# A change to a kernel

A Trainium2 kernel in raw Bass for eight cores. Each change is traced through the code before it is run; then its result is given, and at the end why.

## The inputs

From the reference program:

~~~python
D_MODEL = 1024
BATCH = 8
SEQ = 2048
DEPTH = 4
N_MIXERS = 2
N_CONV_LAYERS = (DEPTH + 1) // 2
N_SG_LAYERS = DEPTH // 2
CONV_WIDTH = 3
CONV_GROUPS = 16
SG_WIDTH = D_MODEL
SG_GROUPS = 8
SG_GROUP_DIM = SG_WIDTH // SG_GROUPS
CHUNK = 128
D_FF = int(-(-(8 * D_MODEL // 3) // 256) * 256) if (8 * D_MODEL) % 3 == 0 else ((8 * D_MODEL // 3) // 256 + 1) * 256
PLE_DIM = 256
RMS_EPS = 1e-6
LN_EPS = 1e-5
kernel_name = "hybrid_shortconv_gmlp_trunk"
def setup_inputs(seed: int = 0) -> dict:
    key = jax.random.key(seed)
    ks = jax.random.split(key, 24)
    f32 = jnp.float32
    D = D_MODEL
    def nrm(k, shape, scale):
        return jax.random.normal(k, shape, f32) * scale
    def gain(k, shape):
        return 1.0 + 0.02 * jax.random.normal(k, shape, f32)
    causal = np.tril(np.ones((CHUNK, CHUNK), dtype=np.float32))
    return {
        "x": nrm(ks[0], (BATCH, SEQ, D), 1.0),
        "p": nrm(ks[1], (DEPTH, BATCH, SEQ, PLE_DIM), 1.0),
        "mix_norm": gain(ks[2], (DEPTH, D)),
        "conv_w_in": nrm(ks[3], (N_CONV_LAYERS, D, 3 * D), D ** -0.5),
        "conv_w": nrm(ks[4], (N_CONV_LAYERS, CONV_WIDTH, D), CONV_WIDTH ** -0.5),
        "conv_w_out": nrm(ks[5], (N_CONV_LAYERS, D, D), D ** -0.5),
        "sg_w_in": nrm(ks[6], (N_SG_LAYERS, D, 2 * SG_WIDTH), D ** -0.5),
        "sg_v_gain": gain(ks[7], (N_SG_LAYERS, SG_WIDTH)),
        "sg_v_bias": nrm(ks[8], (N_SG_LAYERS, SG_WIDTH), 0.02),
        "sg_w_spatial": nrm(ks[9], (N_SG_LAYERS, SG_GROUPS, CHUNK, CHUNK), 0.5 * CHUNK ** -0.5) * causal,
        "sg_b_spatial": gain(ks[10], (N_SG_LAYERS, SG_GROUPS, CHUNK)),
        "sg_w_out": nrm(ks[11], (N_SG_LAYERS, SG_WIDTH, D), SG_WIDTH ** -0.5),
        "ffn_norm": gain(ks[12], (DEPTH, D)),
        "ffn_w_gate": nrm(ks[13], (DEPTH, D, D_FF), D ** -0.5),
        "ffn_w_up": nrm(ks[14], (DEPTH, D, D_FF), D ** -0.5),
        "ffn_w_down": nrm(ks[15], (DEPTH, D_FF, D), D_FF ** -0.5),
        "ple_norm": gain(ks[16], (DEPTH, D)),
        "ple_w_gate": nrm(ks[17], (DEPTH, D, D), D ** -0.5),
        "ple_w_proj": nrm(ks[18], (DEPTH, PLE_DIM, D), 0.5 * PLE_DIM ** -0.5),
        "final_norm": gain(ks[19], (D,)),
    }
~~~

## The kernel

This version passes the check below. Parts that the changes do not touch are left out, as marked.

~~~python
from contextlib import ExitStack
import numpy as np
import concourse.bass as bass
import concourse.mybir as mybir
from concourse.bass_utils import run_bass_kernel_spmd
F32 = mybir.dt.float32
BF16 = mybir.dt.bfloat16
ALU = mybir.AluOpType
AF = mybir.ActivationFunctionType
D = 1024
KC = 8
DFF = 2816
FP = 11
PLE = 256
DEPTH = 4
# ... lines 16 to 19 left out
TB = 1024
NB = SEQ // TB
TT = 512
# ... lines 23 to 29 left out
NS = 168
NSTG = 4
STG_EL = 1024
SLOT_EL = 2048
HALF = 5 * SLOT_EL
NOUT = 9
GU_ORDER = tuple((m, p) for p, m in (
# ... lines 37 to 43 stand in the diff
PLE_APPLY_AT = {0: (0, 1, 2), 2: (3,), 3: (4,), 4: (5,), 5: (6,), 6: (7,)}
PRESUM = {"ffn": (("bank", 8), ("sbuf", 6)), "ple": (("bank", 6), ("bank", 6)),
          "mix": (("bank", 8), (None, 0)), "fin": (("bank", 8), (None, 0))}
STATS_AT = {"ffn": {9: ((0, "sum"),)},
            "mix": {10: ((0, "sum"),), 12: ((1, 0), (1, 1)), 13: ((1, 2),), 14: ((1, 3),), 15: ((1, 4),)}}
STATS_AT["fin"] = STATS_AT["mix"]
STATS_REST = {"ffn": ("sum", 6, 7), "mix": (5, 6, 7), "fin": (5, 6, 7)}
# ... lines 51 to 58 left out
def at_turn(b, L):
    return L == DEPTH - 1 and b + 1 < NB
class Counts:
# ... lines 62 to 65 left out
    def inc(self, name, *key, by=1):
        n = self.n[name] = self.n.get(name, 0) + by
        assert self.value.setdefault((name,) + key, n) == n, (name, key)
        return self.sems[name], by
    def when(self, name, *key):
        return self.sems[name], self.value.get((name,) + key, 0)
class Dry:
    def then_inc(self, sem, by):
        return self
    def wait_ge(self, sem, value):
        return self
    def matmul(self, *args, **kw):
        return self
    def activation(self, *args, **kw):
        return self
    def tensor_tensor(self, *args, **kw):
        return self
# ... lines 83 to 97 left out
        return self
class Once:
    def __init__(self, eng):
        self.eng = eng
        self.seen = {}
    def wait_ge(self, sem, value):
        if self.seen.get(id(sem), 0) < value:
# ... lines 105 to 111 stand in the diff
def build_program():
    nc = bass.Bass("TRN2", target_bir_lowering=False)
    def din(name, shape):
        return nc.dram_tensor(name, list(shape), F32, kind="ExternalInput").ap()
    xT = din("xT", [D, SEQ])
    pT = din("pT", [DEPTH, PLE, SEQ])
    smalls_d = din("smalls", [128, NS])
# ... lines 119 to 133 left out
    def tl(t):
        return slice(t * TT, (t + 1) * TT)
    with ExitStack() as es:
        def sb(name, shape, dt):
            return es.enter_context(nc.sbuf_tensor(name, list(shape), dt))
        h = sb("h", [128, KC, TB], F32)
        hn = sb("hn", [128, KC, TB], BF16)
        hT = sb("hT", [128, 3, 4, TT], BF16)
        act = sb("act", [128, 2 * FP, TB], BF16)
        aT = sb("aT", [128, 3, FP, TT], BF16)
# ... lines 144 to 146 left out
        p5 = [sb("p5%d" % i, [128, TT], F32) for i in range(2)]
# ... lines 148 to 155 left out
        ps = es.enter_context(nc.psum_tensor("ps", [128, 8, 512], F32))
# ... lines 157 to 186 left out
        def add_conv(b, L):
# ... lines 188 to 191 left out
            def part(name, cp, slot, after):
                off = col[name] + cp * 256
                add_plain(("conv" + name, b, L, cp), wv[:, :, off:off + 256], KC, 256, slot,
                          None if after is None or after[1] < 0 else after)
# ... lines 196 to 277 left out
        def unit_of(use):
            return by_use[use], units[by_use[use]]["off"]
        def landed(use):
            n = by_use[use]
            return "w%d" % units[n]["slot"], n
        def plain_view(use, a, b):
            o = unit_of(use)[1]
            return wbuf[:, o:o + a * b].rearrange("p (a b) -> p a b", a=a)
        def gu_views(b, L, i, m):
            o = unit_of(("gu", b, L, i))[1] + m * 3584
            k1 = wbuf[:, o:o + 1024].rearrange("p (a b) -> p a b", a=4)
            k2 = wbuf[:, o + 1024:o + 2048].rearrange("p (a b) -> p a b", a=4)
            s = [wbuf[:, o + 2048 + n * 512:o + 2560 + n * 512].rearrange("p (a b) -> p a b", a=4) for n in range(3)]
            return {"A11": k1[:, :, 0:128], "A21": k1[:, :, 128:256], "A12": k2[:, :, 0:128],
                    "A22": k2[:, :, 128:256], "S1": s[0], "S2": s[1], "S3": s[2], "S4": k1[:, :, 128:256]}
        def down_views(b, L, q):
            o = unit_of(("down", b, L, q))[1]
            a = wbuf[:, o:o + 5632].rearrange("p (i two c) -> p i two c", two=2, c=256)
# ... lines 296 to 310 stand in the diff
        def gcol(norm):
            return {"mix": C_MIX, "ffn": C_FFN, "ple": C_PLE, "fin": C_FIN}[norm[0]] + \
                (norm[2] * 8 if len(norm) > 2 else 0)
        def after_ple(b, L):
            return ("mix", b, L + 1) if L + 1 < DEPTH else ("fin", b)
        def stat_bank(norm, t):
            return (2, 4)[t] if of_x(norm) and norm[1] > 0 else 6 + t
# ... lines 318 to 321 left out
        def pp_bank(b, L, n):
            return n % (2 if at_turn(b, L) else 3)
# ... lines 324 to 337 left out
        def add_squares(eng, w, at, norm, t, kc):
# ... lines 339 to 344 left out
            eng.tensor_tensor(out=sums[t] if kc == m - 1 else acc, in0=acc, in1=square_of(norm, t, kc)[0],
                              op=ALU.add).then_inc(*at.inc(sem, norm, t, kc))
# ... lines 347 to 350 left out
        def pe_program(pe, at):
            w = Once(pe)
            reader = {}
            def free(bank):
                for key in reader.get(bank, ()):
                    w.wait_ge(*at.when(*key))
            def group(bank, lhs, rhs, n, key, read_by, k_wait=None):
                free(bank)
                for k in range(n):
                    if k_wait is not None:
                        w.wait_ge(*at.when(*k_wait(k)))
                    i = pe.matmul(ps[:, bank, 0:TT], lhs(k), rhs(k), start=(k == 0), stop=(k == n - 1))
                i.then_inc(*at.inc("full", *key))
                reader[bank] = (read_by,)
            def norm_stat(norm, t, term):
                bank = stat_bank(norm, t)
                m = presum(norm, t)[1]
                first = term == ("sum" if m else 0)
                last = term == ("sum" if m == KC else KC - 1)
                if first:
                    free(bank)
                if term == "sum":
                    w.wait_ge(*at.when(acc_sem(norm, t), norm, t, m - 1))
                    src = sums[t]
                else:
                    w.wait_ge(*at.when(*square_by(norm, t, term)))
                    src = square_of(norm, t, term)[0]
                pe.matmul(ps[:, bank, 0:TT], onesD[:], src, start=first, stop=last, skip_group_check=True).then_inc(
                    *at.inc("full", "st", norm, t, "last" if last else term))
                if last:
                    reader[bank] = (("rstd", norm, t) if rstd_in_sbuf(norm, t) else ("hn", norm, t, KC - 1),)
# ... lines 382 to 387 left out
            def hn_mm(use, bank, col, norm, t, key, read_by):
                blk = plain_view(use, KC, 256)
                w.wait_ge(*at.when(*landed(use)))
                group(bank, lambda k: blk[:, k, col * 128:(col + 1) * 128], lambda k: hn[:, k, tl(t)], KC, key, read_by,
                      lambda k: ("hn", norm, t, k))
            def out_proj(b, L, act_key):
                for t in range(2):
                    for dc in range(KC):
                        blk = plain_view(("out", b, L, dc // 2), KC, 256)
                        w.wait_ge(*at.when(*landed(("out", b, L, dc // 2))))
# ... lines 398 to 402 left out
            def conv(b, L):
                def part(name, cc, t):
                    bank = 3 * (cc % 2) + "CXB".index(name)
                    read_by = {"C": ("y2",), "X": ("z",), "B": ("act", "conv")}[name]
                    hn_mm(("conv" + name, b, L, cc // 2), bank, cc % 2, ("mix", b, L), t,
                          ("conv" + name, b, L, cc, t), read_by + (b, L, cc, t))
                if (b, L) == (0, 0):
                    for kc in range(KC):
                        for cc in range(2):
                            if kc == 0:
                                free(3 * cc)
                                w.wait_ge(*at.when(*landed(("convC", b, L, 0))))
                            w.wait_ge(*at.when("hn", ("mix", b, L), 0, kc))
                            i = pe.matmul(ps[:, 3 * cc, 0:TT],
                                          plain_view(("convC", b, L, 0), KC, 256)[:, kc, cc * 128:(cc + 1) * 128],
                                          hn[:, kc, tl(0)], start=(kc == 0), stop=(kc == KC - 1),
                                          skip_group_check=True)
# ... lines 420 to 441 left out
            def sg(b, L):
# ... lines 443 to 446 left out
                def v(tc, cb):
                    csl = slice(tc * 128, (tc + 1) * 128)
                    blks = [plain_view(("v", b, L, cb, kh), 4, 512) for kh in range(2)]
                    for kh in range(2):
                        w.wait_ge(*at.when(*landed(("v", b, L, cb, kh))))
# ... lines 452 to 454 left out
                def mix(tc):
# ... lines 456 to 463 left out
                    for half in range(2):
                        reader[6 + half] = (("act", "mix", b, L, tc, half),)
# ... lines 466 to 472 left out
                for t in range(2):
                    for cp in range(4):
                        for ci in range(2):
                            cc = 2 * cp + ci
                            hn_mm(("u", b, L, cp), 4 + ci, ci, ("mix", b, L), t, ("u", b, L, cc, t),
                                  ("act", "u", b, L, cc, t))
# ... lines 479 to 490 stand in the diff
                n, _ = unit_of(("gu", b, L, 0))
                views = [gu_views(b, L, 0, k) for k in range(2)]
                def mm(m, r, t, kc):
                    bank = 3 * m + r if t == 0 else (2 + 3 * m, 6 + m)[r]
                    if kc == 0:
                        free(bank)
# ... lines 497 to 499 left out
                    w.wait_ge(*at.when("hn", norm, t, kc))
                    i = pe.matmul(ps[:, bank, 0:TT], views[m][("A%d%d" % (r + 1, kc // 4 + 1))][:, kc % 4, :],
                                  hn[:, kc, tl(t)], start=(kc == 0), stop=(kc == KC - 1), skip_group_check=True)
                    if kc == KC - 1:
                        i.then_inc(*at.inc("full", "first", b, L, "gu"[m], "%d%d" % (r + 1, t + 1)))
# ... lines 505 to 523 left out
            def gate_up(b, L):
# ... lines 525 to 527 left out
                for i in range(1, FP):
                    n, _ = unit_of(("gu", b, L, i))
                    views = {m: gu_views(b, L, i, k) for k, m in enumerate("gu")}
                    for m, p in GU_ORDER:
# ... lines 532 to 535 left out
                        if p == "P1":
                            w.wait_ge(*at.when("gcast", n, k0))
                            w.wait_ge(*at.when("hn", norm, 0, 3))
                        elif p == "P5":
                            w.wait_ge(*at.when("s12", n, m, "S1"))
                            w.wait_ge(*at.when("hT", norm, "T1"))
                        elif p == "P6":
                            w.wait_ge(*at.when("seedB", b, L, i, m))
                            w.wait_ge(*at.when("s12", n, m, "S2"))
                            w.wait_ge(*at.when("hT", norm, "T2"))
                        elif p == "P2":
                            w.wait_ge(*at.when("seedB", b, L, i, m))
                            w.wait_ge(*at.when("gcast", n, k0 + 1))
                            w.wait_ge(*at.when("hn", norm, 0, KC - 1))
                        elif p == "P7":
                            w.wait_ge(*at.when("seedC", b, L, i, m))
                            w.wait_ge(*at.when("s34", n, m, "S3"))
                            w.wait_ge(*at.when("hT", norm, "T3"))
                        elif p == "P3":
                            w.wait_ge(*at.when("seedC", b, L, i, m))
                            w.wait_ge(*at.when("s34", n, m, "S4"))
                            w.wait_ge(*at.when("hn", norm, 1, KC - 1))
                        else:
                            w.wait_ge(*at.when("c22", b, L, i, m))
                            w.wait_ge(*at.when("hT", norm, "T4"))
                        product(bank, p, views[m][LHS[p]], HRHS[p], 4, (p, b, L, i, m))
                    quad_readers(b, L, i)
            def down(b, L):
                norm = ("ple", b, L)
                ready = {"P1": lambda k: ("act", "ffn", b, L, k, "11"), "P2": lambda k: ("act", "ffn", b, L, k, "21"),
                         "P3": lambda k: ("act", "ffn", b, L, k, "22"), "P4": lambda k: ("aT", b, L, k, "T4"),
                         "P5": lambda k: ("aT", b, L, k, "T1"), "P6": lambda k: ("aT", b, L, k, "T2"),
                         "P7": lambda k: ("aT", b, L, k, "T3")}
                for q in range(4):
# ... lines 570 to 580 stand in the diff
                        if p in ("P6", "P2"):
                            w.wait_ge(*at.when("seedB", b, L, "down", q))
                        if p in ("P7", "P3"):
                            w.wait_ge(*at.when("seedC", b, L, "down", q))
                        if p == "P3":
                            w.wait_ge(*at.when("s12", n, "S4"))
                        if p == "P4":
# ... lines 588 to 620 stand in the diff
                                norm_stat(("ple", b, L), 1, term)
                        if at_turn(b, L) and 7 <= n <= 10:
                            for kc in range(2 * n - 14, 2 * n - 12):
                                norm_stat(("mix", b + 1, 0), 0, kc)
                        norm_between(norm, t, dc)
                if at_turn(b, L):
                    for kc in range(KC):
                        norm_stat(("mix", b + 1, 0), 1, kc)
# ... lines 629 to 631 left out
            for kc in range(KC):
                norm_stat(("mix", 0, 0), 0, kc)
# ... lines 634 to 642 left out
        def act_program(sc, at):
# ... lines 644 to 657 left out
            def square(norm, t, kc, src, h_key):
                m = presum(norm, t)[1]
                out, slot = square_of(norm, t, kc)
                w.wait_ge(*at.when(*h_key))
# ... lines 662 to 666 left out
                sc.activation(out=out, in_=src[:, kc, tl(t)], func=AF.Square).then_inc(*at.inc("sq", norm, t, kc))
# ... lines 668 to 698 left out
            def norm_between(norm, t, dc, h_key):
# ... lines 700 to 709 left out
                if at_turn(norm[1], DEPTH - 1) and norm[0] == "fin":
                    if n == 5:
                        w.wait_ge(*at.when("full", "down", norm[1], DEPTH - 1, 3, "P3"))
# ... lines 713 to 737 left out
            def conv(b, L):
                j = L // 2
                for cp in range(4):
                    for t in range(2):
                        for ci in range(2):
# ... lines 743 to 753 left out
                            if b > 0 and t == 0:
                                if cc >= 2:
                                    w.wait_ge(*at.when("y2", b, L, cc - 2, 0))
# ... lines 757 to 764 left out
                            sc.activation(out=ps[:, 3 * ci, 0:TT], in_=zb[ci][:, t * TT:(t + 1) * TT], func=AF.Copy,
                                          scale=smalls[:, c0:c0 + 1]).then_inc(*at.inc("tap0", b, L, cc, t))
# ... lines 767 to 794 left out
            def silu(b, L, i, which, bank, *key):
                w.wait_ge(*at.when(*key))
                sc.activation(out=next_tmp("act", "ffn", b, L, i, which), in_=ps[:, bank, 0:TT],
                              func=AF.Silu).then_inc(*at.inc("silu", b, L, i, which))
            def gate_up(b, L):
# ... lines 800 to 806 left out
                for i in range(1, FP):
                    def seed_b(m, c):
                        w.wait_ge(*at.when("full", "P1", b, L, i, m))
# ... lines 810 to 813 left out
                        sc.activation(out=ps[:, c + 1, 0:TT], in_=ps[:, c, 0:TT], func=AF.Copy).then_inc(
                            *at.inc("seedB", b, L, i, m))
                    def p5_of(m, c):
                        w.wait_ge(*at.when("full", "P5", b, L, i, m))
                        if i > 1:
                            w.wait_ge(*at.when("c22", b, L, i - 1, m))
                        sc.activation(out=p5[c // 3][:], in_=ps[:, c + 2, 0:TT], func=AF.Copy).then_inc(
# ... lines 821 to 834 left out
            def down(b, L):
# ... lines 836 to 839 left out
                for q in range(4):
                    base = 3 * (q % 2)
                    w.wait_ge(*at.when("full", "down", b, L, q, "P1"))
                    if q == 0:
                        w.wait_ge(*at.when("silu", b, L, FP - 1, "21"))
                    if q == 1:
                        w.wait_ge(*at.when("act", "ffn", b, L, FP - 1, "21"))
                    if q >= 2:
                        w.wait_ge(*at.when("h", "down", b, L, q - 2, "21"))
                    sc.activation(out=ps[:, base + 1, 0:TT], in_=ps[:, base, 0:TT], func=AF.Copy).then_inc(
                        *at.inc("seedB", b, L, "down", q))
                    if q == 3:
                        square2(2, 0)
                        square2(2, 1)
# ... lines 854 to 867 stand in the diff
            def ple(b, L):
                rstd_of(("ple", b, L), 1)
                for t in range(2):
                    for dc in range(KC):
                        n = t * KC + dc
                        if (0, "sum") in stats_at(after_ple(b, L), n):
                            warm_ln()
                            rstd_of(after_ple(b, L), 0)
                            if at_turn(b, L):
                                rstd_of(("mix", b + 1, 0), 0)
                        w.wait_ge(*at.when("full", "pg", b, L, t, dc))
                        sc.activation(out=next_tmp("hp", "ple", b, L, t, dc), in_=ps[:, G_BANK[n % 3], 0:TT],
                                      func=AF.Sigmoid).then_inc(*at.inc("gate", b, L, t, dc))
                        norm_between(after_ple(b, L), t, dc, lambda tt, kk: ("hp", "ple", b, L, tt, kk))
# ... lines 882 to 895 left out
        def dve_program(v, at):
            w = Once(v)
            outs = [0]
            def apply(norm, t, kcs, src, h_key):
                w.wait_ge(*at.when("rstd", norm, t))
                rstd = rs[:] if rstd_in_sbuf(norm, t) else ps[:, stat_bank(norm, t), 0:TT]
                for kc in kcs:
                    c = gcol(norm) + kc
                    w.wait_ge(*at.when(*h_key(t, kc)))
                    if norm[0] != "fin":
                        v.scalar_tensor_tensor(
                            out=hn[:, kc, tl(t)], in0=src[:, kc, tl(t)], scalar=smalls[:, c:c + 1],
                            in1=rstd, op0=ALU.mult, op1=ALU.mult).then_inc(
                            *at.inc("hn", norm, t, kc))
                    else:
                        o = outs[0]
                        outs[0] += 1
                        if o >= NOUT:
                            w.wait_ge(*at.when("out%d" % (o % NOUT), o - NOUT))
                        v.scalar_tensor_tensor(
                            out=otiles[o % NOUT], in0=src[:, kc, tl(t)], scalar=smalls[:, c:c + 1],
                            in1=rstd, op0=ALU.mult, op1=ALU.mult).then_inc(
                            *at.inc("hn", norm, t, kc))
# ... lines 919 to 929 left out
            def hn_sums(norm, names):
                b11, b12 = hn[:, 0:4, tl(0)], hn[:, 0:4, tl(1)]
                b21, b22 = hn[:, 4:8, tl(0)], hn[:, 4:8, tl(1)]
                for name in names:
                    if name == "T1":
                        w.wait_ge(*at.when("hn", norm, 1, 3))
                        out, in0, in1 = hT[:, 0], b12, b11
                    elif name == "T2":
                        w.wait_ge(*at.when("hn", norm, 1, KC - 1))
                        w.wait_ge(*at.when("hT", norm, "T1"))
# ... lines 940 to 942 left out
                    else:
                        w.wait_ge(*at.when("full", "first", norm[1], norm[2], "u", "22"))
                        w.wait_ge(*at.when("hT", norm, "T3"))
                        out, in0, in1 = b12, b21, hT[:, 1]
                    v.tensor_tensor(out=out, in0=in0, in1=in1, op=ALU.subtract).then_inc(*at.inc("hT", norm, name))
            def gu_sums(b, L, i, m):
                n, _ = unit_of(("gu", b, L, i))
# ... lines 950 to 952 left out
                v.tensor_tensor(out=a["S1"], in0=a["A21"], in1=a["A22"], op=ALU.add).then_inc(
                    *at.inc("s12", n, m, "S1"))
                w.wait_ge(*at.when("s12", n, m, "S1"))
                v.tensor_tensor(out=a["S2"], in0=a["S1"], in1=a["A11"], op=ALU.subtract).then_inc(
# ... lines 957 to 968 left out
            def conv(b, L):
# ... lines 970 to 1007 left out
                src, h_key = (xs, lambda tt, kc: x_key(b, tt, kc)) if L == 0 else (
# ... lines 1009 to 1038 left out
            def sg(b, L):
# ... lines 1040 to 1042 left out
                for g in range(8):
                    o = (g % 4) * 128
                    w.wait_ge(*at.when("full", "wsum", b, L, g // 4))
                    v.scalar_tensor_tensor(
                        out=Rt[:, g * 128:(g + 1) * 128], in0=ps[:, 4 + g // 4, o:o + 128],
                        scalar=smalls[:, vb0 + g:vb0 + g + 1], in1=Rt[:, g * 128:(g + 1) * 128],
                        op0=ALU.mult, op1=ALU.add).then_inc(*at.inc("rtdone", b, L, g))
                def stats_of(tc):
                    pr = tc % 2
                    bank = 2 * (tc % 3)
                    for cb in range(2):
                        w.wait_ge(*at.when("full", "v", b, L, tc, cb))
                        v.bn_stats(out=stats[:, pr, cb, :], in_=ps[:, bank + cb, :]).then_inc(
# ... lines 1056 to 1067 left out
                def mixed(tc):
# ... lines 1069 to 1071 left out
                    for half in range(2):
                        v.tensor_tensor(
# ... lines 1074 to 1076 left out
                            op=ALU.add).then_inc(*at.inc("act", "mix", b, L, tc, half))
                norm = ("mix", b, L)
                h_key = lambda tt, k: ("hp", "ple", b, L - 1, tt, k)
# ... lines 1080 to 1098 left out
            def act_sums(b, L, i, names):
                b11, b12 = act[:, 2 * i, tl(0)], act[:, 2 * i, tl(1)]
                b21, b22 = act[:, 2 * i + 1, tl(0)], act[:, 2 * i + 1, tl(1)]
                for name in names:
# ... lines 1103 to 1108 left out
                    elif name == "T2":
                        w.wait_ge(*at.when("aT", b, L, i, "T1"))
                        out, in0, in1 = aT[:, 1, i, :], b22, aT[:, 0, i, :]
                    else:
                        w.wait_ge(*at.when("act", "ffn", b, L, i, "21"))
                        w.wait_ge(*at.when("aT", b, L, i, "T2"))
                        w.wait_ge(*at.when("aT", b, L, i, "T3"))
                        out, in0, in1 = b12, b21, aT[:, 1, i, :]
                    v.tensor_tensor(out=out, in0=in0, in1=in1, op=ALU.subtract).then_inc(*at.inc("aT", b, L, i, name))
            def down_sums(b, L, q, names):
                n, _ = unit_of(("down", b, L, q))
                a = down_views(b, L, q)
                w.wait_ge(*at.when("cast", n, 5))
                for name in names:
                    if name == "S1":
                        in0, in1, op = a["A21"], a["A22"], ALU.add
                    elif name == "S2":
                        w.wait_ge(*at.when("s12", n, "S1"))
                        in0, in1, op = a["S1"], a["A11"], ALU.subtract
# ... lines 1128 to 1135 stand in the diff
            def gate_up(b, L):
                if b > 0 and L == 0:
                    for o in range(2 * KC - NOUT, 2 * KC):
                        w.wait_ge(*at.when("out%d" % (o % NOUT), o))
                norm = ("ffn", b, L)
                h_key = lambda t, k: ("h", "out", b, L, t, k)
                def mul(i, which, out, bank, name, *key):
                    w.wait_ge(*at.when(name, *key))
                    w.wait_ge(*at.when("silu", b, L, i, which))
                    v.tensor_tensor(out=out, in0=ps[:, bank, 0:TT],
                                    in1=tmp[tmp_of["act", "ffn", b, L, i, which]][:], op=ALU.mult).then_inc(
                        *at.inc("act", "ffn", b, L, i, which))
                apply(norm, 1, range(4), h, h_key)
                mul(0, "11", act[:, 0, tl(0)], 3, "full", "first", b, L, "u", "11")
# ... lines 1150 to 1158 left out
                for i in range(1, FP):
                    def seed_c(m, c):
                        w.wait_ge(*at.when("full", "P6", b, L, i, m))
                        w.wait_ge(*at.when("p5", b, L, i, m))
                        v.tensor_tensor(out=ps[:, c + 2, 0:TT], in0=ps[:, c + 1, 0:TT], in1=p5[c // 3][:],
                                        op=ALU.add).then_inc(*at.inc("seedC", b, L, i, m))
                    def c22(m, c):
                        w.wait_ge(*at.when("full", "P7", b, L, i, m))
# ... lines 1167 to 1170 left out
                        v.tensor_tensor(out=ps[:, 6 + c // 3, 0:TT], in0=ps[:, c + 1, 0:TT], in1=p5[c // 3][:],
                                        op=ALU.add).then_inc(*at.inc("c22", b, L, i, m))
# ... lines 1173 to 1196 left out
            def down(b, L):
                h_key = lambda tt, kc: ("h", "down", b, L, kc // 2, "%d%d" % (kc % 2 + 1, tt + 1))
                for q in range(4):
                    base = 3 * (q % 2)
                    def add(d, t, bank, p):
                        w.wait_ge(*at.when("full", "down", b, L, q, p))
                        v.tensor_tensor(out=h[:, 2 * q + d, tl(t)], in0=ps[:, bank, 0:TT], in1=h[:, 2 * q + d, tl(t)],
                                        op=ALU.add).then_inc(*at.inc("h", "down", b, L, q, "%d%d" % (d + 1, t + 1)))
                    def seed_c():
                        w.wait_ge(*at.when("full", "down", b, L, q, "P6"))
                        w.wait_ge(*at.when("p5", b, L, "down", q))
                        v.tensor_tensor(out=ps[:, base + 2, 0:TT], in0=ps[:, base + 1, 0:TT], in1=p5[q % 2][:],
                                        op=ALU.add).then_inc(*at.inc("seedC", b, L, "down", q))
                        v.tensor_tensor(out=p5[q % 2][:], in0=p5[q % 2][:], in1=h[:, 2 * q + 1, tl(1)],
                                        op=ALU.add).then_inc(*at.inc("x22", b, L, q))
                    def add22():
                        w.wait_ge(*at.when("x22", b, L, q))
                        w.wait_ge(*at.when("full", "down", b, L, q, "P7"))
                        v.tensor_tensor(out=h[:, 2 * q + 1, tl(1)], in0=ps[:, base + 1, 0:TT], in1=p5[q % 2][:],
                                        op=ALU.add).then_inc(*at.inc("h", "down", b, L, q, "22"))
                    def squares(chunks):
                        for t in range(2):
                            for kc in chunks:
                                add_squares(v, w, at, ("ple", b, L), t, kc)
                    if q < 3:
                        seed_c()
                        if q > 0:
                            squares((1,) if q == 1 else (2, 3))
                        add(0, 0, base, "P2")
# ... lines 1226 to 1243 stand in the diff
                h_down = lambda tt, kc: ("h", "down", b, L, kc // 2, "%d%d" % (kc % 2 + 1, tt + 1))
                for t in range(2):
                    for dc in range(KC):
                        bank = pp_bank(b, L, t * KC + dc)
                        gate = tmp[tmp_of["hp", "ple", b, L, t, dc]]
                        if t == 0 and dc in PLE_APPLY_AT:
                            apply(("ple", b, L), 1, PLE_APPLY_AT[dc], h, h_down)
                        norm_between(norm, t, dc, h_key)
                        w.wait_ge(*at.when("full", "pp", b, L, t, dc))
                        w.wait_ge(*at.when("gate", b, L, t, dc))
                        v.tensor_tensor(out=gate[:], in0=ps[:, bank, 0:TT], in1=gate[:], op=ALU.mult).then_inc(
# ... lines 1255 to 1257 left out
                        if t == 1 and at_turn(b, L):
                            w.wait_ge(*at.when("full", "down", b, L, 3, "P3"))
# ... lines 1260 to 1275 left out
        def pool_program(g, at):
# ... lines 1277 to 1282 left out
            def cast(n, p):
                u = units[n]
                _, rows, cols, d0 = u["pieces"][p]
# ... lines 1286 to 1298 left out
            def mask(b, L):
# ... lines 1300 to 1303 left out
                g.affine_select(out=sv, in_=sv, pattern=[[0, 8], [1, 128]], compare_op=ALU.is_ge, fill=0.0,
                                base=0, channel_multiplier=-1).then_inc(*at.inc("wst", b, L, "mask"))
            def mask_cast(b, L):
                s = pnum[sg_unit[b, L], 0]
                w.wait_ge(*at.when("wst", b, L, "mask"))
                w.wait_ge(*at.when("full", "down", b, L - 1, 3, "P3"))
                g.tensor_copy(out=wsT, in_=stgs[s % NSTG][:]).then_inc(*at.inc("wst", b, L))
            def ple(b, L):
# ... lines 1312 to 1324 left out
                for n in range(2 * KC):
                    t, dc = n // KC, n % KC
                    w.wait_ge(*at.when("pm", b, L, t, dc))
                    g.tensor_tensor(out=h[:, dc, tl(t)], in0=h[:, dc, tl(t)],
                                    in1=tmp[tmp_of["hp", "ple", b, L, t, dc]][:], op=ALU.add).then_inc(
# ... lines 1330 to 1343 left out
            def gu_sums(n):
                _, b, L, i = units[n]["use"]
                for k, m in enumerate("gu"):
                    a = gu_views(b, L, i, k)
                    w.wait_ge(*at.when("gcast", n, 2 * k))
                    g.tensor_tensor(out=a["S3"], in0=a["A11"], in1=a["A21"], op=ALU.subtract).then_inc(
                        *at.inc("s34", n, m, "S3"))
                    w.wait_ge(*at.when("s12", n, m, "S2"))
                    w.wait_ge(*at.when("s34", n, m, "S3"))
                    g.tensor_tensor(out=a["S4"], in0=a["A12"], in1=a["S2"], op=ALU.subtract).then_inc(
                        *at.inc("s34", n, m, "S4"))
            for n, u in enumerate(units):
                if u["kind"] == "zpad":
                    b, L = u["b"], u["L"]
                    if b == 0:
                        if L > 0:
                            w.wait_ge(*at.when("full", "down", b, L - 1, 3, "P3"))
# ... lines 1361 to 1391 left out
                elif u["kind"] == "p":
                    b, L = u["b"], u["L"]
                    w.wait_ge(*at.when("full", "P4", b, L, FP - 1, "u"))
                    g.dma_start(out=pt, in_=u["src"]).then_inc(*at.inc("pland", b, L, by=16))
        def sp_program(sp, at):
# ... lines 1397 to 1399 left out
            def load_x(b, t):
                for kc in range(0, KC, 2):
                    sp.dma_start(out=xs[:, kc:kc + 2, tl(t)],
                                 in_=xv[:, kc:kc + 2, b * TB + t * TT:b * TB + (t + 1) * TT]).then_inc(
                        *at.inc(*x_key(b, t, kc), by=16))
            def store(b, t):
                for kc in range(KC):
                    o = (b * 2 + t) * KC + kc
                    w.wait_ge(*at.when("hn", ("fin", b), t, kc))
                    sp.dma_start(out=outT[kc * 128:(kc + 1) * 128, b * TB + t * TT:b * TB + (t + 1) * TT],
                                 in_=otiles[o % NOUT]).then_inc(*at.inc("out%d" % (o % NOUT), o, by=16))
            sp.dma_start(out=smalls[:], in_=smalls_d).then_inc(*at.inc("smalls", by=16))
# ... lines 1412 to 1418 stand in the diff
                    b, L = u["b"], u["L"]
                    w.wait_ge(*at.when("full", "down", b, L - 1, 3, "P3"))
                    sp.dma_start(out=Rt, in_=sg_bs[L // 2:L // 2 + 1, :].broadcast_to([128, D])).then_inc(
                        *at.inc("rt", b, L, by=16))
                    sp.dma_start(out=gainb, in_=sg_gain[L // 2:L // 2 + 1, :].broadcast_to([128, D])).then_inc(
                        *at.inc("gain", b, L, by=16))
                for p, (src, rows, cols, _) in enumerate(u["pieces"]):
# ... lines 1426 to 1436 left out
                if u.get("use") == ("convC", 0, 0, 0):
                    w.wait_ge(*at.when(*landed(("convC", 0, 0, 0))))
# ... lines 1439 to 1447 left out
        at = Counts(sems)
# ... lines 1449 to 1453 left out
        at.n = {}
        with nc.Block() as block:
            @block.tensor
            def _(e):
                pe_program(e, at)
            @block.scalar
            def _(e):
                act_program(e, at)
            @block.vector
            def _(e):
                dve_program(e, at)
            @block.gpsimd
            def _(e):
                pool_program(e, at)
            @block.sync
            def _(e):
# ... lines 1470 to 1502 left out
def kernel(**inputs):
    x = np.asarray(inputs["x"])
    B, T, _ = x.shape
# ... lines 1506 to 1513 left out
~~~

## The check

Each version is built for the chip and then run in the instruction-level simulator with its race detector on. The run must end, and the outputs must be finite and agree with the reference within bounds. A version can fail by a data race, a semaphore race, a deadlock, NaN or inf, wrong values, a read of memory that it has not written, or a refusal by the build. The simulator fills memory that was never written with NaN and refuses most reads of bytes that still belong to an earlier tile.

## Change 1, to the kernel above

~~~diff
--- before.py
+++ after.py
@@ -37,7 +37,7 @@
     ("P1", "g"), ("P5", "g"), ("P1", "u"), ("P5", "u"), ("P6", "g"), ("P2", "g"), ("P6", "u"), ("P2", "u"),
     ("P7", "g"), ("P3", "g"), ("P7", "u"), ("P3", "u"), ("P4", "g"), ("P4", "u")))
 DOWN_ORDER = ("P1", "P5", "P6", "P2", "P7", "P3", "P4")
-DOWN_LAST = ("P1", "P8", "P2", "P9", "P5", "P6", "P7", "P3")
+DOWN_LAST = ("P1", "P7", "P2", "P6", "P4", "P5", "P3")
 APPLY_AT = {"ffn": {3: (0, 1), 4: (2, 3), 5: (4, 5), 6: (6, 7)},
             "mix": {2: (0, 1, 2), 3: (3,), 4: (4, 5), 5: (6,), 6: (7,)}}
 APPLY_AT["fin"] = APPLY_AT["mix"]
@@ -105,7 +105,7 @@
             self.seen[id(sem)] = value
             self.eng.wait_ge(sem, value)
 SEM_NAMES = (["const", "smalls", "rt", "gain", "wst", "cast", "gcast", "s12", "s34", "pland", "full", "sq", "xsq", "acc", "pacc", "ln", "rstd", "warm",
-              "hn", "hT", "h", "hp", "act", "aT", "seedB", "p5", "seedC", "c22", "x22", "tc", "z", "tap0", "y1", "y2",
+              "hn", "hT", "h", "hpart", "hp", "act", "aT", "seedB", "p5", "seedC", "c22", "x22", "tc", "z", "tap0", "y1", "y2",
               "silu", "zpad", "zhalo", "zin", "rtdone", "bns", "mv", "negmu", "lnr0", "lnr1", "lnr2", "vhat", "vg", "gate", "pm"] +
              ["x%d" % i for i in range(8)] + ["land%d" % i for i in range(NSTG)] +
              ["out%d" % i for i in range(NOUT)] + ["w%d" % i for i in range(10)])
@@ -296,15 +296,14 @@
             s = [wbuf[:, o + 5632 + n * 1408:o + 7040 + n * 1408].rearrange("p (a b) -> p a b", a=FP) for n in range(3)]
             return {"A11": a[:, :, 0, 0:128], "A21": a[:, :, 0, 128:256], "A12": a[:, :, 1, 0:128],
                     "A22": a[:, :, 1, 128:256], "S1": s[0], "S2": s[1], "S3": s[2], "S4": a[:, :, 0, 128:256]}
-        LHS = {"P1": "A11", "P2": "A12", "P3": "S4", "P4": "A22", "P5": "S1", "P6": "S2", "P7": "S3",
-               "P8": "A21", "P9": "A22"}
+        LHS = {"P1": "A11", "P2": "A12", "P3": "S4", "P4": "A22", "P5": "S1", "P6": "S2", "P7": "S3"}
         BANK = {"P1": 0, "P2": 0, "P6": 1, "P7": 1, "P4": 1, "P5": 2, "P3": 2}
+        LAST_BANK = {"P1": 3, "P2": 3, "P6": 4, "P7": 5, "P4": 5, "P5": 2, "P3": 2}
         HRHS = {"P1": hn[:, 0:4, tl(0)], "P2": hn[:, 4:8, tl(0)], "P3": hn[:, 4:8, tl(1)], "P4": hn[:, 0:4, tl(1)],
                 "P5": hT[:, 0], "P6": hT[:, 1], "P7": hT[:, 2]}
         actp = act[:].rearrange("p (i two) t -> p i two t", two=2)
         ARHS = {"P1": actp[:, :, 0, tl(0)], "P2": actp[:, :, 1, tl(0)], "P3": actp[:, :, 1, tl(1)],
-                "P4": actp[:, :, 0, tl(1)], "P5": aT[:, 0], "P6": aT[:, 1], "P7": aT[:, 2],
-                "P8": actp[:, :, 0, tl(0)], "P9": actp[:, :, 1, tl(0)]}
+                "P4": actp[:, :, 0, tl(1)], "P5": aT[:, 0], "P6": aT[:, 1], "P7": aT[:, 2]}
         G_BANK = (3, 4, 5)
         def x_key(b, t, kc):
             return ("x%d" % (4 * t + kc // 2), b)
@@ -479,12 +478,12 @@
                         if t == 0 and cp > 0:
                             mix(NCH - 4 + cp)
                 out_proj(b, L, lambda t: ("u", b, L, KC - 1, t))
-            def product(bank, p, lhs, rhs, n, key, k_wait=None):
+            def product(bank, p, lhs, rhs, n, key, k_wait=None, first=("P1", "P5")):
                 for k in range(n):
                     if k_wait is not None:
                         w.wait_ge(*at.when(*k_wait(k)))
                     i = pe.matmul(ps[:, bank, 0:TT], lhs[:, k, :], rhs[:, k, :],
-                                  start=(p in ("P1", "P5", "P8") and k == 0), stop=(k == n - 1), skip_group_check=True)
+                                  start=(p in first and k == 0), stop=(k == n - 1), skip_group_check=True)
                 i.then_inc(*at.inc("full", *key))
             def first_quad(b, L):
                 norm = ("ffn", b, L)
@@ -570,11 +569,14 @@
                     n, _ = unit_of(("down", b, L, q))
                     views = down_views(b, L, q)
                     base = 3 * (q % 2)
-                    for p in (DOWN_LAST if q == 3 else DOWN_ORDER):
-                        bank = 0 if p in ("P8", "P9") else base + BANK[p]
-                        if p in ("P1", "P5", "P8"):
+                    if q == 3:
+                        last_quad(b, L, views)
+                        continue
+                    for p in DOWN_ORDER:
+                        bank = base + BANK[p]
+                        if p in ("P1", "P5"):
                             free(bank)
-                        if p in ("P1", "P2"):
+                        if p == "P1":
                             w.wait_ge(*at.when("cast", n, 5))
                         if p in ("P5", "P6", "P7"):
                             w.wait_ge(*at.when("s12", n, "S%d" % {"P5": 1, "P6": 2, "P7": 3}[p]))
@@ -588,33 +590,62 @@
                             w.wait_ge(*at.when("h", "down", b, L, q, "22"))
                         product(bank, p, views[LHS[p]], ARHS[p], FP, ("down", b, L, q, p),
                                 ready[p] if q == 0 else None)
-                        if q == 3 and p == "P5":
-                            for term in ("sum", 6, 7):
-                                norm_stat(norm, 0, term)
-                        if q == 3 and p == "P6":
-                            for dc in range(2 if at_turn(b, L) else 3):
-                                p_proj(b, L, 0, dc)
                     reader[base] = (("h", "down", b, L, q, "11"),)
-                    reader[base + 1] = (("h", "down", b, L, q, "22"),) + (
-                        (("h", "down", b, L, q, "21"),) if q < 3 else ())
+                    reader[base + 1] = (("h", "down", b, L, q, "22"), ("h", "down", b, L, q, "21"))
                     reader[base + 2] = (("h", "down", b, L, q, "12"),)
+            def last_quad(b, L, views):
+                norm = ("ple", b, L)
+                n, _ = unit_of(("down", b, L, 3))
+                for p in DOWN_LAST:
+                    if p in ("P1", "P7", "P5"):
+                        free(LAST_BANK[p])
+                    if p == "P1":
+                        w.wait_ge(*at.when("cast", n, 5))
+                    if p in ("P6", "P2"):
+                        w.wait_ge(*at.when("seedB", b, L, "down", 3))
+                    if p in ("P5", "P6", "P7", "P3"):
+                        w.wait_ge(*at.when("s12", n, "S%d" % {"P5": 1, "P6": 2, "P7": 3, "P3": 4}[p]))
+                    if p == "P4":
+                        w.wait_ge(*at.when("hpart", b, L, "22+P7"))
+                    if p == "P3":
+                        w.wait_ge(*at.when("h", "down", b, L, 3, "22"))
+                    product(LAST_BANK[p], p, views[LHS[p]], ARHS[p], FP, ("down", b, L, 3, p), first=("P1", "P7", "P5"))
+                    if p == "P5":
+                        for term in ("sum", 6, 7):
+                            norm_stat(norm, 0, term)
+                        for dc in range(2):
+                            p_proj(b, L, 0, dc)
+                reader[3] = (("h", "down", b, L, 3, "11"),)
+                reader[4] = (("hpart", b, L, "12+U"),)
+                reader[5] = (("h", "down", b, L, 3, "21"),)
+                reader[2] = (("h", "down", b, L, 3, "12"),)
             def p_proj(b, L, t, dc):
                 bank = pp_bank(b, L, t * KC + dc)
                 pp = plain_view(("pp", b, L), 2, D)
                 w.wait_ge(*at.when(*landed(("pp", b, L))))
                 w.wait_ge(*at.when("pland", b, L))
-                if t == 0 and dc == 0:
-                    w.wait_ge(*at.when("h", "down", b, L, 3, "21"))
                 group(bank, lambda k: pp[:, k, dc * 128:(dc + 1) * 128], lambda k: pt[:, k, tl(t)], 2,
                       ("pp", b, L, t, dc), ("pm", b, L, t, dc))
             def ple(b, L):
                 norm = after_ple(b, L)
+                blk = plain_view(("pg", b, L, 0), KC, 256)
+                w.wait_ge(*at.when(*landed(("pg", b, L, 0))))
+                for dc in range(2):
+                    free(G_BANK[dc])
+                for kc in range(KC):
+                    w.wait_ge(*at.when("hn", ("ple", b, L), 0, kc))
+                    for dc in range(2):
+                        i = pe.matmul(ps[:, G_BANK[dc], 0:TT], blk[:, kc, dc * 128:(dc + 1) * 128], hn[:, kc, tl(0)],
+                                      start=(kc == 0), stop=(kc == KC - 1), skip_group_check=True)
+                        if kc == KC - 1:
+                            i.then_inc(*at.inc("full", "pg", b, L, 0, dc))
+                            reader[G_BANK[dc]] = (("gate", b, L, 0, dc),)
                 for t in range(2):
                     for dc in range(KC):
                         n = t * KC + dc
-                        hn_mm(("pg", b, L, dc // 2), G_BANK[n % 3], dc % 2, ("ple", b, L), t, ("pg", b, L, t, dc),
-                              ("gate", b, L, t, dc))
-                        if n >= (2 if at_turn(b, L) else 3):
+                        if n >= 2:
+                            hn_mm(("pg", b, L, dc // 2), G_BANK[n % 3], dc % 2, ("ple", b, L), t, ("pg", b, L, t, dc),
+                                  ("gate", b, L, t, dc))
                             p_proj(b, L, t, dc)
                         if n == 0:
                             for term in ("sum", 6, 7):
@@ -854,14 +885,15 @@
                         warm_ln()
                         square2(3, 0)
                         rstd_of(norm, 0)
+                        continue
                     w.wait_ge(*at.when("full", "down", b, L, q, "P5"))
-                    if q >= 2:
+                    if q == 2:
                         w.wait_ge(*at.when("h", "down", b, L, q - 2, "22"))
                     else:
                         w.wait_ge(*at.when("c22", b, L, FP - 1, "gu"[q % 2]))
                     sc.activation(out=p5[q % 2][:], in_=ps[:, base + 2, 0:TT], func=AF.Copy).then_inc(
                         *at.inc("p5", b, L, "down", q))
-                    if 0 < q < 3:
+                    if q > 0:
                         square2(q - 1, 0)
                         square2(q - 1, 1)
                 square2(3, 1)
@@ -1128,8 +1160,6 @@
                     elif name == "S3":
                         in0, in1, op = a["A11"], a["A21"], ALU.subtract
                     else:
-                        if q == 3:
-                            w.wait_ge(*at.when("full", "down", b, L, 3, "P8"))
                         w.wait_ge(*at.when("s12", n, "S3"))
                         in0, in1, op = a["A12"], a["S2"], ALU.subtract
                     v.tensor_tensor(out=a[name], in0=in0, in1=in1, op=op).then_inc(*at.inc("s12", n, name))
@@ -1226,18 +1256,28 @@
                         add22()
                         down_sums(b, L, q + 1, ("S1", "S2"))
                         add(0, 1, base + 2, "P3")
-                        down_sums(b, L, q + 1, ("S3",) if q == 2 else ("S3", "S4"))
+                        down_sums(b, L, q + 1, ("S3", "S4"))
                         add(1, 0, base + 1, "P4")
                     else:
+                        def part(d, t, bank, p, name):
+                            w.wait_ge(*at.when("full", "down", b, L, 3, p))
+                            v.tensor_tensor(out=h[:, 6 + d, tl(t)], in0=ps[:, bank, 0:TT], in1=h[:, 6 + d, tl(t)],
+                                            op=ALU.add).then_inc(*at.inc("hpart", b, L, name))
                         squares((4, 5))
-                        add(0, 0, base, "P2")
-                        down_sums(b, L, 3, ("S4",))
-                        add(1, 0, 0, "P9")
-                        apply(("ple", b, L), 0, range(2), h, h_key)
-                        seed_c()
-                        apply(("ple", b, L), 0, range(2, KC), h, h_key)
-                        add22()
-                        add(0, 1, base + 2, "P3")
+                        part(1, 1, 5, "P7", "22+P7")
+                        add(0, 0, 3, "P2")
+                        w.wait_ge(*at.when("hpart", b, L, "22+P7"))
+                        part(1, 0, 4, "P6", "21+U")
+                        part(1, 1, 4, "P6", "22+U")
+                        part(0, 1, 4, "P6", "12+U")
+                        w.wait_ge(*at.when("hpart", b, L, "21+U"))
+                        add(1, 0, 5, "P4")
+                        w.wait_ge(*at.when("hpart", b, L, "22+U"))
+                        add(1, 1, 2, "P5")
+                        apply(("ple", b, L), 0, range(5), h, h_key)
+                        w.wait_ge(*at.when("hpart", b, L, "12+U"))
+                        add(0, 1, 2, "P3")
+                        apply(("ple", b, L), 0, range(5, KC), h, h_key)
             def ple(b, L):
                 norm = after_ple(b, L)
                 h_key = lambda tt, k: ("hp", "ple", b, L, tt, k)
@@ -1412,7 +1452,7 @@
             load_x(0, 0)
             for n, u in enumerate(units):
                 if u["kind"] == "x":
-                    w.wait_ge(*at.when("full", "down", u["b"] - 1, DEPTH - 1, 3, "P7"))
+                    w.wait_ge(*at.when("full", "down", u["b"] - 1, DEPTH - 1, 3, "P5"))
                     for t in range(2):
                         load_x(u["b"], t)
                 if u["kind"] == "sg":
~~~

### Trace

1. Hunks in order.
- DOWN_LAST becomes P1, P7, P2, P6, P4, P5, P3.
- SEM_NAMES gains `hpart`.
- P8 and P9 leave LHS and ARHS. LAST_BANK is added: P1 and P2 in 3, P6 in 4, P7 and P4 in 5, P5 and P3 in 2.
- `product` takes `first`.
- PE `down` sends q=3 to `last_quad`. Two p_proj calls move inside it, and one `h ... "21"` wait goes.
- PE `ple` interleaves pg 0 and 1 over banks 3 and 4. p_proj now starts at n=2.
- ACT q=3 ends with `continue`, so it makes no p5 copy.
- `down_sums` loses its P8 wait.
- DVE runs S3 and S4 at q=2. At q=3 it adds parts into h.
- The SP x load waits for P5 instead of P7.

2. Is the algebra still right? From the passing quads, with U = P1+P6: C11 = P1+P2, C22 = U+P7+P5, C21 = U+P7+P4, C12 = U+P5+P3. In the new code h[6,t0] gets bank 3 = P1+P2. h[7,t1] gets bank 5 at P7, then bank 4 = U, then bank 2 at P5. h[7,t0] gets U and then bank 5 = P7+P4. h[6,t1] gets U and then bank 2 = P5+P3. All four sums match, each term once.

3. Accumulate bits. P1, P7 and P5 start banks 3, 5 and 2 over all 512 columns. P2, P4 and P3 add to them. P6 has no start and lands on the ACT seed `ps[:, base + 1]`, which is bank 4 since base = 3. The Trainium skill's PSUM page says ACT writes leave the bits alone and a matmul adds where the bit is set. Bank 4's bits must therefore be set already. At q=1 the products P6, P7 and P4 wrote bank 4 across 512 columns, none with start, so they set every bit. Nothing clears them between that quad and P6 of q=3, because the new starts are in banks 3, 5 and 2. U is formed.

4. Bank ownership on entry. free(3) is h q1 "11", free(5) is h q1 "12" and free(2) is h q2 "12". The last reads by DVE of those banks are exactly those adds. The older ACT p5 read of bank 5 precedes seedC, which precedes P3 and h "12". The seed into bank 4 waits for `h down q-2 "21"`, the last add of q=1, so bank 4 is idle.

5. PE against DVE inside the quad.
- Bank 5: `part(1,1,5,"P7",...)` reads after full P7, and P4 waits for hpart "22+P7".
- Bank 3: P2 waits for seedB, which ends ACT's read, and the DVE read waits for full P2.
- Bank 4: three DVE reads follow full P6. The next PE write is pg 1, behind `reader[4]` = "12+U", the last of the three.
- Bank 2: `add(1,1,2,"P5")` raises h "22", and P3 waits for it. The last read raises "12", held in `reader[2]`.

No two engines meet in one bank.

6. Are the DVE read-after-write pairs guarded? The Vector page says the DRAIN does not make them safe. The second h[7,t1] part follows a wait for "22+P7". `add(1,0,5,"P4")` waits for "21+U", `add(1,1,...)` for "22+U", and `add(0,1,...)` for "12+U". hpart increments run 1 to 4 within the quad from DVE alone, in the order 22+P7, 21+U, 22+U, 12+U, so each wait names one fixed count. h increments still run 11, 21, 22, 12.

7. Can S4 overwrite a live A21? S4 is `a[:, :, 0, 128:256]`, the bytes of A21. The PE reader of A21 was P8, now gone. S1 and S3 read it on DVE, and S4 waits for S3, whose count also covers S1 and S2. P1 reads A11, P2 reads A12 and P4 reads A22, all outside those bytes. The removed wait had only P8 to protect. P7, P6, P5 and P3 wait for S3, S2, S1 and S4 respectively. P1's wait for cast 5 covers the later A12 and A22 reads.

8. Deadlock in the quad. ACT q=3 waits for P1, seeds, squares chunks 4 and 5, then chunks 6 and 7 at t=0, which need h 11 and 21. DVE supplies them after P2, P6 and P4, all ahead of P5 on PE. PE then runs norm_stat with "sum", 6 and 7. The sum comes from DVE `squares((4, 5))`, whose ACT squares follow the seed and need of h only q=2's. DVE next needs P5, issued before norm_stat, and then rstd, whose input norm_stat gives. P3 needs h "22", which DVE raises before its `apply`. The first `apply` covers chunks 0 to 4, so it needs no P3. No cycle appears.

9. p_proj inside the quad. dc=0 uses bank 0, freed by h q2 "11". dc=1 uses bank 1, freed by h q2 "22" and "21". The old `h 21` wait guarded bank 0 from P9's read, and bank 0 no longer holds P9. Could landed("pp") depend on a later product? The unit's `after` is in lines left out. The old call sat before P7 and P3. Of the old q=3 products a passing landing could use only P1, P2, P5, P6 or the dropped pair, and all four named ones precede the new call. P7 precedes it too.

10. `ple` on PE. pg 0 and 1 write banks 3 and 4, after h "11" and "12+U". Each bank has its own start at kc=0, so neither clears the other's bits. The landed wait for pg 0 precedes the reads. dc 0 and 1 both lie in block 0, columns 0 to 255. At n=2 hn_mm uses bank 5 after h "21". p_proj for n=2 uses bank 2 after h "12", or bank 0 after pm 0 at the turn. n=0 and n=1 had their p_proj in the quad, so all sixteen are made once. Does the interleave starve anything? hn chunks 5 to 7 need DVE past P3's add, and P3 is earlier on PE. The t=1 norm_stat at n=0 needs square2(3,1) from h 12 and 22. ACT issues it before `rstd_of(ple, 1)` and before any gate, so it runs.

11. ACT p5. At q=3 no copy is made, and no printed q=3 line reads p5 or x22. q=2 still waits for h q0 "22". `square2` runs for 0 at q=1, 1 at q=2 and 2 at q=3, each once. The next layer's p5 write at i=1 follows down's DVE work through its inputs.

12. The x load. xs is placed in left-out lines. Its 8x1024 fp32 fits the 33792 bytes of aT, whose PE readers are P5, P6 and P7. The last of them used to be P7. In the new order it is P5, and matmuls complete in program order. The wait moved accordingly. Waits on q=3 "P3" elsewhere still name the last product.

13. At the turn the mix(b+1) stats use bank 2 from n=7. `free(2)` inside norm_stat waits for h "12", and p_proj alternates between 0 and 1, so bank 2 is untouched before that. Bank 4 is used for t=1 after all the gates.

14. Weighing. Every moved read has its wait, and the sums are complete. The riskiest new access is PE's P4 adding into bank 5 after DVE has read P7 there. `w.wait_ge(*at.when("hpart", b, L, "22+P7"))` closes it. What remains is left-out code naming a removed event, which no printed line shows. The forecast is a pass.

Verdict before the run: it passes the check (chance of passing: 88 in 100).

### Result

The version passed the check. It also gave the right result on a Trainium2 chip.

## Why change 1 passed

A near version failed with a data race:

~~~text
RaceCondition: Single-core race (core 0)
WRITE(aT) without proper synchronization with prior op READ(aT) which is PE instruction #6167, but this WRITE is only synchronized with PE instructions through #6154. The current op is SDMA packets on HWDGE queue of SP (qSPDynamicHW) engines 0,1,2,3,4,5,6,7,8,9,10,11,12,13,14,15 (#288 on engine 0).
Prior Instruction I-7901 :  PE Matmult out=[dt.float32@ps_set+2048:[[4096, 128], [1, 512]]] in=[dt.bfloat16@aT_set+6144:[[16896, 128], [1, 512]], dt.bfloat16@wbuf_set+7168:[[20480, 128], [1, 128]]] start_tensor_calc=False stop_tensor_calc=False tile_size=(128, 128) tile_position=(0, 0) 
[cut]
~~~

From that version to this one:

~~~diff
--- before.py
+++ after.py
@@ -1453,5 +1453,5 @@
             for n, u in enumerate(units):
                 if u["kind"] == "x":
-                    w.wait_ge(*at.when("full", "down", u["b"] - 1, DEPTH - 1, 3, "P7"))
+                    w.wait_ge(*at.when("full", "down", u["b"] - 1, DEPTH - 1, 3, "P5"))
                     for t in range(2):
                         load_x(u["b"], t)
~~~

The easiest place to break it is the SP load of the next block's x. The race message shows that DMA writing `aT`, which P5, P6 and P7 read through `ARHS`. The passing kernel ran P5, P6, P7, so its wait for P7 covered all three. The new `DOWN_LAST` runs P7, P2, P6, P4, P5 after P1, so a wait for P7 leaves P6 and P5 uncovered, while `3, "P5"))` covers all three. The Trainium skill's TensorE page states that matmuls complete in program order, so full P5 includes P7 and P6.

The near version differs only in still waiting for P7. Its message names a matmul reading `aT_set+6144`: 6144 = 12 × 512, which is `aT[:, 1, 1, :]`, the k=1 matmul of P6, writing at 2048 = 4 × 512, bank 4. The DMA was ordered only through #6154. The read is #6167, 13 later, which fits 11 matmuls of P2 and two of P6 if #6154 is P7's last. The deciding rule, that a write must wait for the last reader of its bytes, comes from the code and the message.

Inside the quad, the bank 5 hand-over is kept by PE's wait for `"22+P7"`, and `free` with the new `reader` entries guards the later banks. The near version's chip behaviour is not run.

The trace in hindsight. The forecast was right. Step 12 decided the place the near version broke: it named P5 as the last reader of `aT` under the new order and gave the moved wait as the cover. Its numbers hold: 3 × 11 × 512 × 2 = 33792 bytes for `aT`, against 8 × 1024 × 4 = 32768 for x. Step 14 ranked the bank 5 hand-over as riskier; its named wait does close it. Step 9 rested on the left-out `after` of the pp unit, and step 12 on the left-out placement of xs; the message confirms the latter, and the passing run finds no deadlock from the former. Step 14's doubt about a left-out line naming a removed event is settled too, as far as the check can show.

To carry over. When the order of products in a queue changes, recheck every wait on another queue that names one product as the last reader of a buffer, and move it to the product that now reads last.
